# A change to a kernel

A Trainium2 kernel in Tile for eight cores. Each change is traced through the code before it is run; then its result is given, and at the end why.

## The inputs

From the reference program:

~~~python
D_MODEL = 1024
BATCH = 1
SEQ = 512
DEPTH = 2
HEAD_DIM = 64
A_GROUPS = ((128, 1), (512, 4), (2048, 16))
A_HEADS_PER_GROUP = 4
A_HEADS = A_HEADS_PER_GROUP * len(A_GROUPS)
A_WIDTH = A_HEADS * HEAD_DIM
B_HEADS = D_MODEL // HEAD_DIM
B_WIDTH = B_HEADS * HEAD_DIM
N_A = DEPTH // 2
N_B = DEPTH - N_A
D_FF = 2816
CONV_W = 3
ROPE_DIM = HEAD_DIM // 4
ROPE_THETA = 500000.0
BLK = 128
EPS = 1e-6
NEG = -1e30
kernel_name = "yoco_dilated_fox_convffn_trunk"
_drawn_inputs = setup_float32
def setup_float32(seed: int = 0) -> dict:
    key = jax.random.key(0)
    ks = jax.random.split(key, 14)
    def nrm(k, shape, fan_in):
        return jax.random.normal(k, shape, jnp.float32) * fan_in ** -0.5
    return {
        "x": jax.random.normal(ks[0], (BATCH, SEQ, D_MODEL), jnp.float32),
        "norm_gains": 1.0 + 0.05 * jax.random.normal(ks[1], (DEPTH, 4, D_MODEL), jnp.float32),
        "w_qkv_a": nrm(ks[2], (N_A, D_MODEL, 3 * A_WIDTH), D_MODEL),
        "w_o_a": nrm(ks[3], (N_A, A_WIDTH, D_MODEL), A_WIDTH),
        "w_q_b": nrm(ks[4], (N_B, D_MODEL, B_WIDTH), D_MODEL),
        "w_o_b": nrm(ks[5], (N_B, B_WIDTH, D_MODEL), B_WIDTH),
        "kv_norm": 1.0 + 0.05 * jax.random.normal(ks[6], (D_MODEL,), jnp.float32),
        "w_kvf": nrm(ks[7], (D_MODEL, 2 * B_WIDTH + B_HEADS), D_MODEL),
        "b_f": 3.0 + 0.5 * jax.random.normal(ks[8], (B_HEADS,), jnp.float32),
        "w_up": nrm(ks[9], (DEPTH, D_MODEL, 2 * D_FF), D_MODEL),
        "conv_w": nrm(ks[10], (DEPTH, CONV_W, 2 * D_FF), CONV_W),
        "conv_b": 0.01 * jax.random.normal(ks[11], (DEPTH, 2 * D_FF), jnp.float32),
        "w_down": nrm(ks[12], (DEPTH, D_FF, D_MODEL), D_FF),
    }
def setup_float32(seed=0):
    import zlib
    import numpy as np
    out = dict(_drawn_inputs(seed))
    spreads = {}
    factors = {'conv_b': 4.734}
    for name, (base, spread) in spreads.items():
        noise = np.random.default_rng([zlib.crc32(name.encode()), seed]).standard_normal(out[name].shape)
        drawn = base * np.exp(spread * noise) if base else spread * noise
        out[name] = __import__('jax').numpy.asarray(drawn.astype(out[name].dtype))
    for name, factor in factors.items():
        out[name] = (out[name] * factor).astype(out[name].dtype)
    return out
def setup_inputs():
    return {k: jnp.asarray(v).astype(jnp.bfloat16) for k, v in setup_float32(0).items()}
~~~

## The kernel

This version passes the check below. Parts that the changes do not touch are left out, as marked.

~~~python
import numpy as np
import ml_dtypes
from concourse import bass, mybir
from concourse.replica_groups import PhysicalAddress, get_dma_mask_from_physical, logical_to_physical_core_id
BF = mybir.dt.bfloat16
F32 = mybir.dt.float32
ACT = mybir.ActivationFunctionType
ALU = mybir.AluOpType
AX = mybir.AxisListType
ET = mybir.EngineType
P = 128
T = 512
H = 256
D = 1024
KC = 8
OT = 32
FF = 352
EPS = 1e-6
NEG = -1e30
GROUPS = [list(range(8))]
SUBS = ((0, 128), (128, 128), (256, 96))
def input_shard_spec():
    return {}
def _tables():
# ... lines 25 to 28 left out
    def m(q, k, g):
        d = q[:, None] - k[None, :]
        ok = (d >= 0) & (d <= 128) if g == 0 else (d >= 0) & (d % (4 if g == 1 else 16) == 0)
        return np.where(ok, 0.0, NEG)
    for par in range(2):
# ... lines 34 to 56 left out
def kernel(tc, ins, outs):
# ... lines 58 to 68 left out
    with ExitStack() as st:
        wp = st.enter_context(tc.sbuf_pool(name="wp", bufs=1))
        ps = st.enter_context(tc.psum_pool(name="ps", bufs=1))
        def psM(name, dtype=F32):
            return ps.tile([P, 512 if dtype == F32 else 1024], dtype, tag="psM", name=name, bufs=5)
        def psN(name, dtype=F32):
            return ps.tile([P, 512 if dtype == F32 else 1024], dtype, tag="psN", name=name, bufs=3)
        def after(ins, fn):
            with tc.issue_after(ins.ins):
                return fn()
        EXPSET, GELUSET = "natural_log_exp_and_others", "gelu_apprx_tanh_and_others"
        nc.scalar.preload_act_table_set(EXPSET)
        def warm(dst, n, w=512):
            for _ in range(n):
                nc.tensor.matmul(dst[:, 0:w], ident, ones[:, 0:w], start=True, stop=True, skip_group_check=True)
        def sb(shape, dtype, name):
            return wp.tile(shape, dtype, name=name)
# ... lines 86 to 96 left out
        xt_in = [wp.tile([P, D], BF, tag=f"xt{i}", name=f"x{i}") for i in range(4)]
        wqkv = wp.tile([P, KC, 9, 64], BF, tag="wqkv", name="wqkv")
        wq_src = ins["w_qkv_a"][0].rearrange("(c p) (q j f) -> p c q j f", p=P, q=9, j=4)
        def load_x(hf):
            for o in range(2):
                pp = par if o == 0 else 1 - par
                nc.sync.dma_start(out=xt_in[2 * hf + o][:], in_=xv[P * hf:P * hf + P, bass.ds(pp, 1), :].rearrange("u o d -> u (o d)"))
        load_x(0)
# ... lines 105 to 113 left out
        for hf in range(2):
            nc.sync.dma_start(out=xown[hf * OT:(hf + 1) * OT], in_=x[bass.ds(pid * OT + hf * H, OT), :])
        nc.sync.dma_start(out=maskB[:].rearrange("p a b -> p (a b)"), in_=masks_d[bass.ds(par, 1), :, 512:1536].rearrange("o p f -> p (o f)"))
        woAB = wp.tile([P, 8, D], BF, tag="big", bufs=2, name="woAB")
# ... lines 118 to 125 left out
        nc.sync.dma_start(out=cw_in[12:16], in_=ins["conv_b"].rearrange("l (h f) -> (l h) f", h=2)[:, bass.ds(pid * FF, FF)])
        dep_on = [None]
        def late_dma(**kw):
            d = nc.sync.dma_start(**kw)
            if dep_on[0] is not None:
                tc.add_manual_dep(d.ins, dep_on[0].ins.name, mybir.DependencyInfo(mybir.DependencyClass.Sync, mybir.DependencyReason.DATA), reason="defer")
            return d
        wup = [sb([P, KC, 2, FF], BF, f"wup{l}") for l in range(2)]
        wdn = [sb([P, 3, D], BF, f"wdn{l}") for l in range(2)]
        def load_up(l):
            src = ins["w_up"][l].rearrange("(c p) (g f) -> p c g f", p=P, g=2)
            for k in range(0, KC, 4):
                for g in range(2):
                    late_dma(out=wup[l][:, k:k + 4, g], in_=src[:, k:k + 4, g, bass.ds(pid * FF, FF)])
        def load_down(l):
            for s, (o, n) in enumerate(SUBS):
                late_dma(out=wdn[l][0:n, s], in_=ins["w_down"][l][bass.ds(pid * FF + o, n), :])
        wk = sb([P, KC, P], BF, "wk")
# ... lines 144 to 148 left out
        wob = wp.tile([P, 8, D], BF, tag="big", bufs=2, name="wob")
        def load_layer1():
            late_dma(out=sel[:], in_=sel_d[bass.ds(pid, 1)].rearrange("o p f -> p (o f)"))
            kvf = ins["w_kvf"].rearrange("(c p) f -> p c f", p=P)
            late_dma(out=wf[:], in_=kvf[:, :, 2 * D:2 * D + 16])
            late_dma(out=wk[:], in_=kvf[:, :, bass.ds(pid * P, P)])
            late_dma(out=wq[:], in_=ins["w_q_b"][0].rearrange("(c p) f -> p c f", p=P)[:, :, bass.ds(pid * P, P)])
            late_dma(out=wv[:], in_=kvf[:, :, bass.ds(pid * P + D, P)])
            late_dma(out=bf_in[:], in_=ins["b_f"].rearrange("(p o) -> p o", o=1))
        def load_wob():
            late_dma(out=wob[:], in_=ins["w_o_b"][0].rearrange("(c p) f -> p c f", p=P))
# ... lines 160 to 164 left out
        def gain_row(l, n):
            i = (l * 4 + n) * 8
            return gt[:, i:i + 8]
        sqj = sb([P, D], BF, "sqj")
        xT = [wp.tile([P, KC, P], BF, tag=f"xT{i}", name=f"xT{i}") for i in range(4)]
# ... lines 170 to 175 left out
        QKT = [sb([P, 2, P], BF, f"QKT{hf}") for hf in range(2)]
        QKT2 = [sb([P, 2, P], BF, f"QKT2{hf}") for hf in range(2)]
        KO = [sb([64, P], BF, f"KO{hf}") for hf in range(2)]
        SA = [sb([P, 8, 2, 16], BF, f"SA{hf}") for hf in range(2)]
        RA = [sb([P, 8, 2, 16], BF, f"RA{hf}") for hf in range(2)]
        PT0 = [wp.tile([P, 4 + 4 * hf, P], BF, tag="PT", bufs=2, name=f"PT0{hf}") for hf in range(2)]
        h = [sb([P, KC, OT], F32, f"h{hf}") for hf in range(2)]
        for hf in range(2):
            nc.gpsimd.memset(SA[hf][64:128], 0.0)
        def x_transpose(i):
            pt = psN(f"pt{i}", BF)
            for k in range(KC):
                nc.tensor.transpose(pt[:, k * P:(k + 1) * P], xt_in[i][:, k * P:(k + 1) * P], ident)
            nc.vector.tensor_copy(xT[i][:].rearrange("p k t -> p (k t)"), pt[:])
        def x_square(hf, o):
            nc.scalar.activation(sqj[:], xt_in[2 * hf + o][:], ACT.Square, accum_out=ssq0[hf][:, o:o + 1])
        def x_rstd(hf):
            nc.scalar.activation(rstd0[hf][:], ssq0[hf][:], ACT.Ln, bias=epst[:], scale=1.0 / D)
            nc.scalar.activation(rstd0[hf][:], rstd0[hf][:], ACT.Exp, scale=-0.5)
        def fold_qkv(k):
            nc.vector.tensor_scalar(wqkv[:, k], wqkv[:, k], gt[:, k:k + 1], None, ALU.mult)
        pqk, pqv, pqo = {}, {}, {}
        def mm_qk(hf, k):
            nc.tensor.matmul(pqk[hf][:, 0:384], xT[2 * hf][:, k, :], wqkv[:, k, 0:6, :], start=(k == 0), stop=(k == KC - 1))
        def mm_v(hf, k):
            nc.tensor.matmul(pqv[hf][:, 0:192], xT[2 * hf][:, k, :], wqkv[:, k, 6:9, :], start=(k == 0), stop=(k == KC - 1))
        def mm_oth(hf, k):
            nc.tensor.matmul(pqo[hf][:, 0:128], xT[2 * hf + 1][:, k, :], wqkv[:, k, 3:7:3, :], start=(k == 0), stop=(k == KC - 1))
        def evac_qk(hf):
            nc.scalar.activation(qk[hf][:].rearrange("p a b -> p (a b)"), pqk[hf][:, 0:384], ACT.Copy, scale=rstd0[hf][:, 0:1])
        def evac_v(hf):
            nc.scalar.activation(v0[hf][:].rearrange("p a b -> p (a b)"), pqv[hf][:, 0:192], ACT.Copy, scale=rstd0[hf][:, 0:1])
        def evac_oth(hf):
            nc.vector.tensor_scalar(ko[hf][:, 0], pqo[hf][:, 0:64], rstd0[hf][:, 1:2], None, ALU.mult)
            nc.vector.tensor_scalar(vo[hf][:], pqo[hf][:, 64:128], rstd0[hf][:, 1:2], None, ALU.mult)
        def rope_apply(eng, r, i, n, name):
            t1 = sb([P, n, 16], F32, f"t1_{name}")
            t2 = sb([P, n, 16], F32, f"t2_{name}")
            def tab(a, b, c):
                return rope[:, i, a, b:c].unsqueeze(1).to_broadcast([P, n, c - b])
            eng.tensor_tensor(t1[:], r, tab(0, 0, 16), ALU.mult)
            eng.tensor_tensor(t2[:, :, 0:8], r[:, :, 8:16], tab(1, 0, 8), ALU.mult)
            eng.tensor_tensor(t2[:, :, 8:16], r[:, :, 0:8], tab(1, 8, 16), ALU.mult)
            eng.tensor_tensor(r, t1[:], t2[:], ALU.add)
        Ss = {}
        def s_masks(hf):
            mk, w = (maskA, 256) if hf == 0 else (maskB, 512)
            Ss[hf] = [psM(f"S{hf}{i}") for i in range(2)]
            mf = mk[:].rearrange("p a b -> p (a b)")
            for i in (1, 0):
                nc.tensor.matmul(Ss[hf][i][:, 0:w], ident, mf[:, i * w:(i + 1) * w], start=True, stop=False)
        def qk_transpose(hf):
            pt = psN(f"ptq{hf}", BF)
            p2 = psN(f"ptk{hf}", BF)
            nc.tensor.transpose(pt[:, 0:128], qk[hf][:, 0:2, :].rearrange("p a b -> p (a b)"), ident)
            nc.tensor.transpose(pt[:, 128:256], qk[hf][:, 3:5, :].rearrange("p a b -> p (a b)"), ident)
            nc.tensor.transpose(p2[64:128, 0:128], qk[hf][:, 2, :], ident)
            nc.tensor.transpose(p2[64:128, 128:256], qk[hf][:, 5, :], ident)
            nc.tensor.transpose(p2[0:64, 256:384], ko[hf][:, 0, :], ident)
            nc.scalar.copy(QKT[hf][:, 0:2].rearrange("p a b -> p (a b)"), pt[:, 0:256])
            nc.vector.tensor_copy(QKT2[hf][64:128].rearrange("p a b -> p (a b)"), p2[64:128, 0:256])
            nc.vector.tensor_copy(KO[hf][:], p2[0:64, 256:384])
        def s_qk(hf):
            S0, S1 = Ss[hf]
            n = hf + 1
            mms = []
            for g, Q in enumerate((QKT, QKT2)):
                for b in range(n):
                    mms.append((S1[:, (g * n + b) * P:(g * n + b + 1) * P], Q[hf][64:128, 0], Q[b][64:128, 1]))
            for i, a in enumerate(mms):
                nc.tensor.matmul(*a, start=False, stop=(i == len(mms) - 1))
            mms = []
            for b in range(n):
                mms.append((S0[:, 2 * b * P:(2 * b + 1) * P], QKT[hf][0:64, 0], QKT[b][0:64, 1]))
                mms.append((S0[:, (2 * b + 1) * P:(2 * b + 2) * P], QKT[hf][0:64, 0], KO[b][:]))
            for i, a in enumerate(mms):
                nc.tensor.matmul(*a, start=False, stop=(i == len(mms) - 1))
        nm0, pe0, L0, dg0 = {}, {}, {}, {}
        def a_max(hf):
            w = 256 * (hf + 1)
            nm = nm0[hf] = wp.tile([P, 4], F32, tag="nm", bufs=4, name=f"nma{hf}")
            nc.vector.reduce_max(nm[:, 0:1], Ss[hf][1][:, 0:w], axis=AX.X)
            nc.vector.reduce_max(nm[:, 1:2], Ss[hf][0][:, 0:w], axis=AX.X)
            nc.vector.tensor_scalar(nm[:, 2:3], nm[:, 0:1], nm[:, 1:2], -0.125, ALU.max, ALU.mult)
        def a_exp(hf, between=None):
            w = 256 * (hf + 1)
            pe = pe0[hf] = wp.tile([P, 1024], BF, tag="pe", bufs=3, name=f"pea{hf}")
            L = L0[hf] = wp.tile([P, 2], F32, tag="L", bufs=4, name=f"La{hf}")
            for i in (1, 0):
                nc.scalar.activation(pe[:, i * w:(i + 1) * w], Ss[hf][i][:, 0:w], ACT.Exp, bias=nm0[hf][:, 2:3], scale=0.125, accum_out=L[:, i:i + 1])
                if i == 1 and between is not None:
                    between()
        def a_diag(hf):
            L = L0[hf]
            nc.vector.tensor_tensor(L[:, 0:1], L[:, 0:1], L[:, 1:2], ALU.add)
            nc.vector.reciprocal(L[:, 0:1], L[:, 0:1])
            dg = dg0[hf] = wp.tile([P, P], BF, tag="dg", bufs=6, name=f"dga{hf}")
            nc.vector.tensor_scalar(dg[:], ident, L[:, 0:1], None, ALU.mult)
        def a_pT(hf):
            n = 2 * (hf + 1)
            for half in range(2):
                pT = psN(f"pTa{hf}{half}")
                for b in range(n):
                    bb = half * n + b
                    nc.tensor.matmul(pT[:, b * P:(b + 1) * P], pe0[hf][:, bb * P:(bb + 1) * P], dg0[hf][:], start=True, stop=True)
                (nc.vector.tensor_copy if half == 0 else nc.scalar.copy)(PT0[hf][:, half * n:(half + 1) * n], pT[:, 0:n * P].rearrange("p (b q) -> p b q", b=n))
        def a_pv(hf):
            O = psN(f"O{hf}")
            n = hf + 1
            for b in range(n):
                nc.tensor.matmul(O[0:64, 0:P], v0[b][:, 0, :], PT0[hf][:, 2 * b, :], start=(b == 0), stop=False, skip_group_check=True)
                nc.tensor.matmul(O[0:64, 0:P], vo[b][:], PT0[hf][:, 2 * b + 1, :], start=False, stop=(b == n - 1), skip_group_check=True)
            for b in range(n):
                nc.tensor.matmul(O[64:128, 0:P], v0[b][:, 1, :], PT0[hf][:, 2 * n + b, :], start=(b == 0), stop=(b == n - 1), skip_group_check=True)
            for b in range(n):
                nc.tensor.matmul(O[0:64, P:2 * P], v0[b][:, 2, :], PT0[hf][:, 3 * n + b, :], start=(b == 0), stop=(b == n - 1), skip_group_check=True)
            nc.vector.tensor_copy(SA[hf][:, :, 0, :], O[:, 0:P].rearrange("p (s u) -> p s u", s=8))
            return nc.vector.tensor_copy(SA[hf][0:64, :, 1, :], O[0:64, P:2 * P].rearrange("p (s u) -> p s u", s=8))
        class Exchange:
            def __init__(self, hf, items, **kw):
                self.dsts = [d for d, _ in items]
                with tc.collective(replica_groups=GROUPS, shared_outs=self.dsts, sems=len(items), stream=f"half{hf}") as cc:
                    self.cc, self.sems = cc, cc.sems
                    self.incs = [cc.remote_dma_broadcast_einops(d, s, remote_sem=cc.sems[n], **kw) for n, (d, s) in enumerate(items)]
            def wait(self):
                for sem, inc, d in zip(self.sems, self.incs, self.dsts):
                    self.cc.wait_inc(sem, inc, acquire=[d])
        A2A = dict(rearrange="R p S f -> S p R f")
        GATHER = dict(repeat="R p f -> S p R f")
        def a_send(hf):
            return Exchange(hf, [(RA[hf][:].rearrange("p r a f -> p r (a f)"), SA[hf][:].rearrange("p s a f -> p s (a f)"))], **A2A)
        def mix0(hf):
            mix = psN(f"mixa{hf}")
            for m in range(KC):
                for jj in range(4):
                    for a, w in ((0, woA), (1, woB)):
                        rhs = RA[hf][:, 2 * jj:2 * jj + 2, a, :].rearrange("p r u -> p u r")
                        mm = nc.tensor.matmul(mix[:, m * OT:(m + 1) * OT], w[:, jj, m * P:(m + 1) * P], rhs, start=(jj == 0 and a == 0), stop=(jj == 3 and a == 1))
            return mix, mm
        def square_of(src, name):
            sq = wp.tile([P, KC, OT], BF, tag="sq", bufs=3, name=f"sq{name}")
            nc.scalar.activation(sq[:], src, ACT.Square)
            return sq
        def rstd_from(sq, name):
            pm = psN(f"pm{name}")
            for k in range(KC):
                nc.tensor.matmul(pm[:, 0:OT], onesD[:], sq[:, k, :], start=(k == 0), stop=(k == KC - 1))
            r = wp.tile([P, OT], F32, tag="rstd", bufs=4, name=f"rs{name}")
            nc.scalar.activation(r[:], pm[:, 0:OT], ACT.Ln, bias=epst[:])
            return r, nc.scalar.activation(r[:], r[:], ACT.Exp, scale=-0.5)
        XT, R2 = {}, {}
        r2_exp = {}
        hb_last = {}
        def bc(row, ks=slice(0, KC)):
            return row[:, ks].unsqueeze(2).to_broadcast([P, ks.stop - ks.start, OT])
        def rb(r, n):
            return r[:].unsqueeze(1).to_broadcast([P, n, OT])
        halves = (slice(0, 4), slice(4, 8))
        def gather(hf, hb, name):
            XT[hf] = [wp.tile([P, 8, 4 * OT], BF, tag=f"XT{hf}{q}", bufs=1, name=f"XT{name}{q}") for q in range(2)]
            return Exchange(hf, [(XT[hf][q][:], hb[:, ks].rearrange("p k t -> p (k t)")) for q, ks in enumerate(halves)], **GATHER)
        class AddGather:
            def __init__(self, src, hf, l, n, name, g2=None):
                self.src = src[:, 0:H].rearrange("p (k t) -> p k t", k=KC)
                self.hf, self.l, self.n, self.name, self.g2 = hf, l, n, name, g2
                self.hb = wp.tile([P, KC, OT], BF, tag="hb", bufs=3, name=f"hb{name}")
                self.mg = wp.tile([P, KC, OT], F32, tag="mg", bufs=2, name=f"mg{name}")
                if g2 is not None:
                    self.g12 = wp.tile([P, KC], F32, tag="g12", bufs=2, name=f"g12{name}")
                    self.base = wp.tile([P, KC, OT], F32, tag="hg", bufs=2, name=f"hg{name}")
                    self.acc = wp.tile([P, KC, OT], F32, tag="mgg", bufs=2, name=f"mgg{name}")
                    nc.gpsimd.tensor_tensor(self.g12[:], gain_row(l, n), gain_row(*g2), ALU.mult)
                    nc.gpsimd.tensor_tensor(self.base[:], h[hf][:], bc(gain_row(*g2)), ALU.mult)
                else:
                    self.base, self.acc, self.g12 = h[hf], self.mg, gain_row(l, n)
            def square(self):
                self.sq = square_of(self.src, self.name)
                nc.vector.tensor_tensor(self.acc[:], self.src, bc(self.g12), ALU.mult)
            def rstd(self):
                self.r, _ = rstd_from(self.sq, self.name)
            def send(self):
                hf, hb, acc = self.hf, self.hb, self.acc
                for q, ks in enumerate(halves):
                    nc.vector.tensor_tensor(acc[:, ks], acc[:, ks], rb(self.r, 4), ALU.mult)
                    hb_last[hf] = nc.vector.tensor_tensor(hb[:, ks], self.base[:, ks], acc[:, ks], ALU.add)
                self.ex = gather(hf, hb, self.name)
            def update(self):
                hf, mg = self.hf, self.mg
                if self.g2 is not None:
                    nc.vector.tensor_tensor(mg[:], self.src, bc(gain_row(self.l, self.n)), ALU.mult)
                    nc.vector.tensor_tensor(mg[:], mg[:], rb(self.r, KC), ALU.mult)
                eng = nc.vector if self.g2 is not None else nc.gpsimd
                eng.tensor_tensor(h[hf][:], h[hf][:], mg[:], ALU.add)
                self.sq2 = square_of((h[hf] if self.g2 is not None else self.hb)[:], self.name + "n")
            def send_r2(self):
                hf = self.hf
                R = R2[hf] = wp.tile([P, 8, OT], F32, tag=f"R2{hf}", bufs=1, name=f"R2{self.name}")
                r2, r2_exp[hf] = rstd_from(self.sq2, self.name + "n")
                self.ex2 = Exchange(hf, [(R[:], r2[:])], **GATHER)
            def all_but_r2(self):
                self.square()
                self.rstd()
                self.send()
                self.update()
        def r2v(hf):
            return R2[hf][:].rearrange("p r t -> p (r t)")
        def xt_k(hf, k):
            return XT[hf][k // 4][:, :, (k % 4) * OT:(k % 4 + 1) * OT]
        cwt = sb([P, 3, 16], F32, "cwt")
        dgc = [sb([P, 2, 3, P], BF, f"dgc{l}") for l in range(2)]
        def conv_consts():
            pcw = psN("pcw", BF)
            for s, (o, n) in enumerate(SUBS):
                nc.tensor.transpose(pcw[0:n, s * 16:(s + 1) * 16], cw_in[:, o:o + n], ident[0:16, 0:16])
            nc.vector.tensor_copy(cwt[:].rearrange("p a b -> p (a b)")[0:96], pcw[0:96, 0:48])
            nc.vector.tensor_copy(cwt[:].rearrange("p a b -> p (a b)")[96:128, 0:32], pcw[96:128, 0:32])
        def conv_diags(l):
            n = SUBS[2][1]
            for hf in range(2):
                for jx in range(3):
                    i = (l * 3 + jx) * 2 + hf
                    nc.vector.tensor_scalar(dgc[l][0:n, hf, jx, 0:n], ident[0:n, 0:n], cwt[0:n, 2, i:i + 1], None, ALU.mult)
        pus, ap_t, gels = {}, {}, {}
        G = {}
        gi = [None]
        def up(l, hf, sx, half, ks=range(KC)):
            o, n = SUBS[sx]
            key = (hf, sx, half)
            if ks[0] == 0:
                pus[key] = psM(f"pu{l}{hf}{sx}{half}")
            for k in ks:
                mm = nc.tensor.matmul(pus[key][0:n, 0:H], wup[l][:, k, half, o:o + n], xt_k(hf, k), start=(k == 0), stop=(k == KC - 1))
            return mm
        tap = {}
        def conv1(l, hf, sx, half):
            o, n = SUBS[sx]
            cw = [cwt[0:n, sx, (l * 3 + jx) * 2 + half:(l * 3 + jx) * 2 + half + 1] for jx in range(3)]
            nm = f"{l}{hf}{sx}{half}"
            if hf == 0:
                ap_t[sx, half] = wp.tile([P, T + 2], BF, tag=f"ap{sx}{half}", name=f"ap{nm}")
                nc.gpsimd.memset(ap_t[sx, half][:, 0:2], 0.0)
            if (sx, half) == (0, 0):
                G[hf] = wp.tile([P, 3, H], BF, tag=f"G{hf}", name=f"G{l}{hf}")
            t0, t1 = hf * H, (hf + 1) * H
            ap = ap_t[sx, half]
            nc.vector.tensor_tensor(ap[0:n, 2 + t0:2 + t1], pus[hf, sx, half][0:n, 0:H], r2v(hf)[0:n], ALU.mult)
            if sx == 2:
                pc = psM(f"pc{nm}")
                for jx in range(3):
                    nc.tensor.matmul(pc[0:n, 0:H], dgc[l][0:n, half, jx, 0:n], ap[0:n, t0 + jx:t1 + jx], start=(jx == 0), stop=(jx == 2))
                tap[hf, sx, half] = pc
            else:
                ts = tap[hf, sx, half] = [wp.tile([P, H], BF, tag=f"cv{i}", bufs=3, name=f"cv{nm}{i}") for i in range(3)]
                for jx in (2, 1, 0):
                    src = ap[0:n, jx + t0:jx + t1]
                    if jx == 0:
                        nc.vector.tensor_scalar(ts[jx][0:n], src, cw[jx], None, ALU.mult)
                    else:
                        nc.scalar.activation(ts[jx][0:n], src, ACT.Copy, scale=cw[jx])
        def conv2(l, hf, sx, half):
            o, n = SUBS[sx]
            cb = cwt[0:n, sx, 12 + l * 2 + half:13 + l * 2 + half]
            t = tap[hf, sx, half]
            if sx < 2:
                a, b, c = t
                nc.vector.tensor_tensor(c[0:n], c[0:n], b[0:n], ALU.add)
                nc.vector.tensor_tensor(c[0:n], c[0:n], a[0:n], ALU.add)
                t = c
            if half == 0:
                gels[hf, sx] = wp.tile([P, H], BF, tag="gel", bufs=4, name=f"gel{l}{hf}{sx}")
                gi[0] = nc.scalar.activation(gels[hf, sx][0:n], t[0:n, 0:H], ACT.Gelu_apprx_tanh, bias=cb)
            else:
                nc.vector.scalar_tensor_tensor(G[hf][0:n, sx], t[0:n, 0:H], cb, gels[hf, sx][0:n], ALU.add, ALU.mult)
        CH = 2
        SR, RR, pds = {}, {}, {}
        def rs_alloc(l, hf):
            SR[hf] = [wp.tile([P, 8, 8 // CH, OT], BF, tag=f"SR{hf}", bufs=CH, name=f"SR{l}{hf}{c}") for c in range(CH)]
            RR[hf] = [wp.tile([P, 8, 8 // CH * OT], BF, tag=f"RR{hf}", bufs=CH, name=f"RR{l}{hf}{c}") for c in range(CH)]
        def down(l, hf, m, sxs=(0, 1, 2), w=2):
            if sxs[0] == 0:
                pds[hf, m] = psM(f"pd{l}{hf}{m}")
            pd = pds[hf, m]
            for i in range(w):
                for sx in sxs:
                    n = SUBS[sx][1]
                    nc.tensor.matmul(pd[:, i * H:(i + 1) * H], wdn[l][0:n, sx, (m + i) * P:(m + i + 1) * P], G[hf][0:n, sx], start=(sx == 0), stop=(sx == 2))
            if sxs[-1] == 2:
                c, mi = divmod(m, 8 // CH)
                dst = SR[hf][c][:, :, mi:mi + w, :]
                src = pd[:, 0:w * H].rearrange("p (m s t) -> p s m t", m=w, s=8)
                if (m // w) % 2 == 0:
                    return nc.vector.tensor_copy(dst, src)
                return nc.scalar.copy(dst, src)
        def rs(hf):
            return Exchange(hf, [(RR[hf][c][:], SR[hf][c][:].rearrange("p s m t -> p s (m t)")) for c in range(len(SR[hf]))], **A2A)
        def rs_sum(l, hf):
            f = psN(f"f{l}{hf}")
            w = 8 // CH * OT
            for c in range(CH):
                for r in range(8):
                    nc.tensor.matmul(f[:, c * w:(c + 1) * w], ident, RR[hf][c][:, r, :], start=(r == 0), stop=(r == 7), skip_group_check=True)
            return f
        def ffn(l, ag, mixb, pre, mid):
            seq = [(hf, sx, half) for hf in range(2) for sx in range(3) for half in range(2)]
            def u(i):
                up(l, *seq[i])
            def c1(i):
                conv1(l, *seq[i])
            def c2(i):
                conv2(l, *seq[i])
            for q in range(2):
                for half in range(2):
                    up(l, 0, 0, half, range(4 * q, 4 * q + 4))
                if q == 0:
                    ag[0].send_r2()
            u(2)
            ag[0].ex2.wait()
            mixb()
            ag[1].square()
            u(3)
            ag[1].rstd()
            c1(0)
            ag[1].send()
            c1(1)
            ag[1].update()
            u(4)
            ag[1].ex.wait()
            c1(2)
            u(5)
            ag[1].send_r2()
            after(r2_exp[1], lambda: nc.scalar.preload_act_table_set(GELUSET))
            pre()
            c2(0)
            c1(3)
            c2(1)
            u(6)
            ag[1].ex2.wait()
            c1(4)
            c2(2)
            u(7)
            c1(5)
            c2(3)
            c2(4)
            u(8)
            c1(6)
            c2(5)
            u(9)
            c1(7)
            c2(6)
            u(10)
            c1(8)
            c2(7)
            rs_alloc(l, 0)
            rs_alloc(l, 1)
            down(l, 0, 0)
            c1(9)
            down(l, 0, 2)
            c2(8)
            c1(10)
            down(l, 0, 4)
            c2(9)
            down(l, 0, 6)
            rsA = rs(0)
            c2(10)
            after(gi[0], lambda: nc.scalar.preload_act_table_set(EXPSET))
            u(11)
            mid("d0")
            rsA.wait()
            down(l, 1, 0, (0, 1), 1)
            down(l, 1, 1, (0, 1), 1)
            c1(11)
            mid("d1")
            c2(11)
            mid("d2")
            down(l, 1, 0, (2,), 1)
            down(l, 1, 1, (2,), 1)
            mid("d3")
            down(l, 1, 2)
            down(l, 1, 4)
            mid("d4")
            down(l, 1, 6)
            return rs(1)
        K1 = sb([P, T], BF, "K1")
        Q1 = sb([P, T], BF, "Q1")
        VT = [sb([P, H], BF, f"VT{hf}") for hf in range(2)]
# ... lines 561 to 564 left out
        SB = [sb([P, 8, OT], BF, f"SB{hf}") for hf in range(2)]
        RB = [sb([P, 8, OT], BF, f"RB{hf}") for hf in range(2)]
        pk, pq1, pv1, pf = {}, {}, {}, {}
        def proj(dst, w, hf, ks, n=P):
            for k in ks:
                mm = nc.tensor.matmul(dst[0:n, 0:H], w[:, k, :], xt_k(hf, k), start=(k == 0), stop=(k == KC - 1))
            return mm
        def qkv1(hf, send):
            pf[hf], pk[hf], pq1[hf], pv1[hf] = (psM(f"{n}{hf}") for n in ("pf", "pk", "pq1", "pv1"))
            for q in range(2):
                ks = range(4 * q, 4 * q + 4)
                proj(pf[hf], wf, hf, ks, 16)
                mm = proj(pk[hf], wk, hf, ks)
                if q == 0:
                    send()
                proj(pq1[hf], wq, hf, ks)
            proj(pv1[hf], wv, hf, range(KC))
            return mm
        def forget(hf):
            ts = slice(hf * H, (hf + 1) * H)
            nc.vector.tensor_tensor(fz[hf][:], pf[hf][0:16, 0:H], r2v(hf)[0:16], ALU.mult)
            nc.scalar.activation(fa[hf][:], fz[hf][:], ACT.Abs, bias=bfc[:])
            nc.scalar.activation(fa[hf][:], fa[hf][:], ACT.Exp, scale=-1.0)
            nc.scalar.activation(fa[hf][:], fa[hf][:], ACT.Ln, bias=1.0)
            nc.vector.tensor_tensor(K1[:, ts], pk[hf][:, 0:H], r2v(hf), ALU.mult)
            nc.vector.tensor_scalar(fm[hf][:], fz[hf][:], bfc[:], 0.0, ALU.add, ALU.min)
            nc.vector.tensor_tensor(Q1[:, ts], pq1[hf][:, 0:H], r2v(hf), ALU.mult)
            init = 0.0 if hf == 0 else fc[0][:, H - 1:H]
            nc.vector.tensor_tensor_scan(fc[hf][:], fm[hf][:], fa[hf][:], init, ALU.add, ALU.subtract)
            nc.vector.tensor_copy(crow[0:16, ts], fc[hf][:])
            nc.vector.tensor_tensor(crow[32:48, ts], fc[hf][:], crow[0:16, ts], ALU.subtract)
            nc.vector.tensor_tensor(VT[hf][:], pv1[hf][:, 0:H], r2v(hf), ALU.mult)
        def v_transpose(hf):
            pvt = psN(f"pvt{hf}", BF)
            for i in range(2):
                nc.tensor.transpose(pvt[:, i * P:(i + 1) * P], VT[hf][:, i * P:(i + 1) * P], ident)
            nc.scalar.copy(V1[:, 2 * hf:2 * hf + 2].rearrange("p i d -> p (i d)"), pvt[:, 0:H])
        Sx, nmx, pex, Lx, dgx, PTx, o1 = {}, {}, {}, {}, {}, {}, {}
        def sA(i):
            W = (i + 1) * P
            if i == 0:
                Sx[0] = [S[:, 256:384] for S in Sx[1]]
            else:
                Sx[i] = [psM(f"S1{i}{hd}") for hd in range(2)]
            for hd in range(2):
# ... lines 610 to 615 left out
        def sS(i):
            W = (i + 1) * P
            for hd in range(2):
                nc.tensor.matmul(Sx[i][hd][:, 0:W], sel[:, hd * P:(hd + 1) * P], crow[:, 0:W], start=False, stop=(i != 1))
        def sB(i):
            W = (i + 1) * P
            nm = wp.tile([P, 4], F32, tag="nm", bufs=4, name=f"nmb{i}")
            for hd in range(2):
                nc.vector.reduce_max(nm[:, hd:hd + 1], Sx[i][hd][:, 0:W], axis=AX.X)
            nc.vector.tensor_scalar(nm[:, 0:2], nm[:, 0:2], -0.125, None, ALU.mult)
            nmx[i] = nm
        def sX(i):
            W = (i + 1) * P
            nm = nmx[i]
            pe = wp.tile([P, 2, 512], BF, tag="pe", bufs=3, name=f"peb{i}")
            L = wp.tile([P, 2], F32, tag="L", bufs=4, name=f"Lb{i}")
            for hd in range(2):
                nc.scalar.activation(pe[:, hd, 0:W], Sx[i][hd][:, 0:W], ACT.Exp, bias=nm[:, hd:hd + 1], scale=0.125, accum_out=L[:, hd:hd + 1])
            pex[i], Lx[i] = pe, L
        def sC(i):
            nc.vector.reciprocal(Lx[i][:], Lx[i][:])
            dgx[i] = []
            for hd in range(2):
                dg = wp.tile([P, P], BF, tag="dg", bufs=6, name=f"dgb{i}{hd}")
                nc.vector.tensor_scalar(dg[:], ident, Lx[i][:, hd:hd + 1], None, ALU.mult)
                dgx[i].append(dg)
        def sD(tiles):
            blocks = [(i, b) for i in tiles for b in range(i + 1)]
            PT = wp.tile([P, 2, 4, P], BF, tag="PT", bufs=2, name=f"PT{tiles[0]}")
            for i in tiles:
                PTx[i] = PT[:, :, 2:3] if i == 0 else PT
            for hd in range(2):
                pT = psM(f"pTc{tiles[0]}{hd}")
                for n, (i, b) in enumerate(blocks):
                    nc.tensor.matmul(pT[:, n * P:(n + 1) * P], pex[i][:, hd, b * P:(b + 1) * P], dgx[i][hd][:], start=True, stop=True)
                nb = len(blocks)
                (nc.vector.tensor_copy if hd == 0 else nc.scalar.copy)(PT[:, hd, 0:nb], pT[:, 0:nb * P].rearrange("p (b q) -> p b q", b=nb))
        def sE(tiles):
            hf = tiles[0] // 2
            if hf not in o1:
                o1[hf] = psN(f"o1{hf}")
            for i in tiles:
                c = (i % 2) * P
                for hd in range(2):
                    for b in range(i + 1):
                        nc.tensor.matmul(o1[hf][hd * 64:(hd + 1) * 64, c:c + P], V1[:, b, hd * 64:(hd + 1) * 64], PTx[i][:, hd, b, :],
                                         start=(b == 0), stop=(b == i), skip_group_check=True)
            c0, n = min(tiles) % 2, len(tiles)
            return nc.vector.tensor_copy(SB[hf][:, 4 * c0:4 * c0 + 4 * n, :], o1[hf][:, c0 * P:(c0 + n) * P].rearrange("p (s t) -> p s t", t=OT))
        def mix1(hf):
            mix = psN(f"mixb{hf}")
            for m in range(KC):
                for r in range(8):
                    mm = nc.tensor.matmul(mix[:, m * OT:(m + 1) * OT], wob[:, r, m * P:(m + 1) * P], RB[hf][:, r, :], start=(r == 0), stop=(r == 7))
            return mix
        def b_send(hf):
            return Exchange(hf, [(RB[hf][:], SB[hf][:])], **A2A)
        with tc.manual_schedule(engines={ET.PE, ET.DVE, ET.Activation}):
            pg = psN("pg", BF)
            nc.tensor.transpose(pg[:, 0:72], gains_in[:], ident[0:72, 0:72])
            nc.vector.tensor_copy(gt[:], pg[:, 0:72])
            x_transpose(0)
            x_transpose(1)
            for k in range(KC):
                fold_qkv(k)
            x_square(0, 0)
            x_square(0, 1)
            x_rstd(0)
            for hf in range(2):
                pqk[hf], pqv[hf], pqo[hf] = psM(f"pqk{hf}"), psM(f"pqv{hf}"), psM(f"pqo{hf}")
                if hf == 0:
                    for k in range(KC):
                        mm_oth(0, k)
                        mm_qk(0, k)
# ... lines 690 to 696 left out
            x_transpose(2)
            qk_transpose(0)
            x_square(1, 0)
            s_qk(0)
# ... lines 701 to 703 left out
            for k in range(KC):
                mm_qk(1, k)
            px = psN("px", BF)
            for k in range(KC):
                nc.tensor.transpose(px[:, k * 64:(k + 1) * 64], xown[:, k * P:(k + 1) * P], ident[0:64, 0:64])
            pxv = px[:, 0:512].rearrange("p (k f t) -> p k f t", k=8, f=2)
            for hf in range(2):
                nc.vector.tensor_copy(h[hf][:], pxv[:, :, hf])
            x_square(1, 1)
            x_rstd(1)
            a_diag(0)
            for k in range(KC):
                mm_oth(1, k)
            a_pT(0)
            evac_qk(1)
            for k in range(KC):
                mm_v(1, k)
            a_last = a_pv(0)
            xa = a_send(0)
            evac_oth(1)
            rope_apply(nc.gpsimd, ko[1][:, :, 0:16], 3, 1, "o1")
            rope_apply(nc.vector, qk[1][:, :, 0:16], 2, 6, "q1")
            evac_v(1)
            s_masks(1)
            qk_transpose(1)
            s_qk(1)
            xa.wait()
            conv_consts()
            a_max(1)
            mix, _ = mix0(0)
            ag = {0: AddGather(mix, 0, 0, 1, "m0a", (0, 2))}
            a_exp(1, ag[0].square)
            ag[0].rstd()
            a_diag(1)
            ag[0].send()
            a_pT(1)
            ag[0].update()
            a_pv(1)
            xa = a_send(1)
            ag[0].ex.wait()
            dep_on[0] = a_last
            load_up(0)
            conv_diags(0)
            def mixb0():
                xa.wait()
                mix, _ = mix0(1)
                ag[1] = AddGather(mix, 1, 0, 1, "m0b", (0, 2))
            def pre0():
                dep_on[0] = hb_last[1]
                load_down(0)
                load_layer1()
                load_wob()
            def fold1(ws):
                for w in ws:
                    for k in range(KC):
                        g = gain_row(1, 0) if w is wq else gt[:, 64:72]
                        nc.vector.tensor_scalar(w[:, k], w[:, k], g[:, k:k + 1], None, ALU.mult)
            def ffn_sum(l, hf, n, name):
                f = rs_sum(l, hf)
                ag[hf] = AddGather(f, hf, l, n, name)
                ag[hf].square()
            def mid0(at):
                if at == "d2":
                    ffn_sum(0, 0, 3, "e0a")
                elif at == "d3":
                    ag[0].rstd()
                    ag[0].send()
                elif at == "d4":
                    ag[0].update()
                    fold1([wf, wk])
            rsB = ffn(0, ag, mixb0, pre0, mid0)
# ... lines 775 to 796 left out
            ag[1].ex.wait()
            dep_on[0] = qkv1(1, ag[1].send_r2)
            load_up(1)
            load_down(1)
# ... lines 801 to 815 left out
            xb.wait()
            mix = mix1(0)
            ag[0] = AddGather(mix, 0, 1, 1, "m1a", (1, 2))
            ag[0].square()
            sX(2)
# ... lines 821 to 831 left out
            oall = {1: wp.tile([OT, 2, 8, 512], BF, tag="big", bufs=2, name="oall1")}
            for r in range(8):
                nc.vector.memset(oall[1][:, :, r], 0.0)
            def mixb1():
                xb.wait()
                mix = mix1(1)
                ag[1] = AddGather(mix, 1, 1, 1, "m1b", (1, 2))
            orow = {0: wp.tile([OT, D], BF, tag="xt0", name="orowA")}
            tail = wp.tile([OT, 2, D], F32, tag="wqkv", name="tail")
            htok, fg = tail[:, 0], tail[:, 1]
            grow = wp.tile([OT, D], BF, tag="xt2", name="grow")
            fin = {}
            def pre1():
                nc.scalar.dma_start(out=grow[:], in_=ins["norm_gains"][1, 3:4, :].to_broadcast([OT, D]))
            def mid1(at):
                if at == "d0":
                    hb2 = wp.tile([P, KC, OT], BF, tag="hb", bufs=3, name="hb2")
                    nc.gpsimd.tensor_copy(hb2[:], h[1][:])
                    ph = psN("ph", BF)
                    for k in range(KC):
                        nc.tensor.transpose(ph[0:OT, k * P:(k + 1) * P], hb2[:, k, :], ident)
                    nc.scalar.copy(htok, ph[0:OT, :])
                elif at == "d2":
# ... lines 855 to 857 left out
                    fin["mg"] = wp.tile([P, KC, OT], F32, tag="mg", bufs=2, name="mgfa")
                    nc.vector.tensor_tensor(fin["mg"][:], fin["src"], bc(gain_row(1, 3)), ALU.mult)
                elif at == "d3":
                    r, _ = rstd_from(fin["sq"], "fa")
                    mg = fin["mg"]
                    hb = fin["hb"] = wp.tile([P, KC, OT], BF, tag="hb", bufs=3, name="hbfa")
                    nc.vector.tensor_tensor(mg[:], mg[:], rb(r, KC), ALU.mult)
                    nc.vector.tensor_tensor(hb[:], h[0][:], mg[:], ALU.add)
                elif at == "d4":
                    po = psN("po", BF)
                    for k in range(KC):
                        nc.tensor.transpose(po[0:OT, k * P:(k + 1) * P], fin["hb"][:, k, :], ident)
# ... lines 870 to 886 left out
        oall[0] = wp.tile([OT, 8, D], BF, tag="big", bufs=2, name="oall0")
# ... lines 888 to 910 left out
        orow[1] = wp.tile([OT, 2, 512], BF, tag="xt3", name="orowB")
        for q in range(2):
            cs = slice(q * 512, (q + 1) * 512)
            nc.vector.scalar_tensor_tensor(orow[1][:, q], fg[:, cs], rf[:], htok[:, cs], ALU.mult, ALU.add)
        to_root([orow[1][:, q] for q in range(2)], [oall[1][:, q] for q in range(2)])
        for q in range(2):
            nc.sync.dma_start(out=out[0, H:T].rearrange("(r p) d -> p r d", r=8)[:, :, q * 512:(q + 1) * 512], in_=oall[1][:, q])
~~~

## The check

Each version is built for the chip and then run in the instruction-level simulator with its race detector on. The run must end, and the outputs must be finite and agree with the reference within bounds. A version can fail by a data race, a semaphore race, a deadlock, NaN or inf, wrong values, a read of memory that it has not written, or a refusal by the build. The simulator fills memory that was never written with NaN and refuses most reads of bytes that still belong to an earlier tile. Tile gives a tile its slot at its first write; tiles of one tag take their slots in the order in which the code first writes them, while other ready work may be reordered; a deadlock over slots is found when the kernel is built.

## Change 1, to the kernel above

~~~diff
--- before.py
+++ after.py
@@ -224,8 +224,9 @@
             mf = mk[:].rearrange("p a b -> p (a b)")
             for i in (1, 0):
                 nc.tensor.matmul(Ss[hf][i][:, 0:w], ident, mf[:, i * w:(i + 1) * w], start=True, stop=False)
-        def qk_transpose(hf):
+        def qk_transpose(hf, wn=0):
             pt = psN(f"ptq{hf}", BF)
+            warm(psN(f"scr{hf}"), wn)
             p2 = psN(f"ptk{hf}", BF)
             nc.tensor.transpose(pt[:, 0:128], qk[hf][:, 0:2, :].rearrange("p a b -> p (a b)"), ident)
             nc.tensor.transpose(pt[:, 128:256], qk[hf][:, 3:5, :].rearrange("p a b -> p (a b)"), ident)
@@ -271,10 +272,12 @@
             nc.vector.reciprocal(L[:, 0:1], L[:, 0:1])
             dg = dg0[hf] = wp.tile([P, P], BF, tag="dg", bufs=6, name=f"dga{hf}")
             nc.vector.tensor_scalar(dg[:], ident, L[:, 0:1], None, ALU.mult)
-        def a_pT(hf):
+        def a_pT(hf, wn=0):
             n = 2 * (hf + 1)
             for half in range(2):
                 pT = psN(f"pTa{hf}{half}")
+                if half == 0:
+                    warm(pT, wn)
                 for b in range(n):
                     bb = half * n + b
                     nc.tensor.matmul(pT[:, b * P:(b + 1) * P], pe0[hf][:, bb * P:(bb + 1) * P], dg0[hf][:], start=True, stop=True)
@@ -304,8 +307,9 @@
         GATHER = dict(repeat="R p f -> S p R f")
         def a_send(hf):
             return Exchange(hf, [(RA[hf][:].rearrange("p r a f -> p r (a f)"), SA[hf][:].rearrange("p s a f -> p s (a f)"))], **A2A)
-        def mix0(hf):
+        def mix0(hf, wn=0):
             mix = psN(f"mixa{hf}")
+            warm(mix, wn)
             for m in range(KC):
                 for jj in range(4):
                     for a, w in ((0, woA), (1, woB)):
@@ -398,11 +402,12 @@
         pus, ap_t, gels = {}, {}, {}
         G = {}
         gi = [None]
-        def up(l, hf, sx, half, ks=range(KC)):
+        def up(l, hf, sx, half, ks=range(KC), wn=0):
             o, n = SUBS[sx]
             key = (hf, sx, half)
             if ks[0] == 0:
                 pus[key] = psM(f"pu{l}{hf}{sx}{half}")
+                warm(pus[key], wn)
             for k in ks:
                 mm = nc.tensor.matmul(pus[key][0:n, 0:H], wup[l][:, k, half, o:o + n], xt_k(hf, k), start=(k == 0), stop=(k == KC - 1))
             return mm
@@ -485,28 +490,28 @@
                 conv2(l, *seq[i])
             for q in range(2):
                 for half in range(2):
-                    up(l, 0, 0, half, range(4 * q, 4 * q + 4))
+                    up(l, 0, 0, half, range(4 * q, 4 * q + 4), 8 if q == half == 0 else 0)
                 if q == 0:
                     ag[0].send_r2()
             u(2)
             ag[0].ex2.wait()
+            c1(0)
+            c1(1)
             mixb()
             ag[1].square()
             u(3)
             ag[1].rstd()
-            c1(0)
             ag[1].send()
-            c1(1)
+            c1(2)
+            u(4)
             ag[1].update()
-            u(4)
             ag[1].ex.wait()
-            c1(2)
+            c1(3)
             u(5)
             ag[1].send_r2()
             after(r2_exp[1], lambda: nc.scalar.preload_act_table_set(GELUSET))
             pre()
             c2(0)
-            c1(3)
             c2(1)
             u(6)
             ag[1].ex2.wait()
@@ -662,8 +667,9 @@
                                          start=(b == 0), stop=(b == i), skip_group_check=True)
             c0, n = min(tiles) % 2, len(tiles)
             return nc.vector.tensor_copy(SB[hf][:, 4 * c0:4 * c0 + 4 * n, :], o1[hf][:, c0 * P:(c0 + n) * P].rearrange("p (s t) -> p s t", t=OT))
-        def mix1(hf):
+        def mix1(hf, wn=0):
             mix = psN(f"mixb{hf}")
+            warm(mix, wn)
             for m in range(KC):
                 for r in range(8):
                     mm = nc.tensor.matmul(mix[:, m * OT:(m + 1) * OT], wob[:, r, m * P:(m + 1) * P], RB[hf][:, r, :], start=(r == 0), stop=(r == 7))
@@ -725,18 +731,18 @@
             rope_apply(nc.vector, qk[1][:, :, 0:16], 2, 6, "q1")
             evac_v(1)
             s_masks(1)
-            qk_transpose(1)
+            qk_transpose(1, 3)
             s_qk(1)
             xa.wait()
             conv_consts()
             a_max(1)
-            mix, _ = mix0(0)
+            mix, _ = mix0(0, 2)
             ag = {0: AddGather(mix, 0, 0, 1, "m0a", (0, 2))}
             a_exp(1, ag[0].square)
             ag[0].rstd()
             a_diag(1)
             ag[0].send()
-            a_pT(1)
+            a_pT(1, 6)
             ag[0].update()
             a_pv(1)
             xa = a_send(1)
@@ -749,7 +755,7 @@
                 mix, _ = mix0(1)
                 ag[1] = AddGather(mix, 1, 0, 1, "m0b", (0, 2))
             def pre0():
-                dep_on[0] = hb_last[1]
+                dep_on[0] = r2_exp[1]
                 load_down(0)
                 load_layer1()
                 load_wob()
~~~

### Trace

1. The hunks in order.
 - `qk_transpose(hf, wn=0)`: makes a new psN tile `scr{hf}` and runs `warm` on it (PE writes, 512 fp32 columns, one bank).
 - `a_pT(hf, wn=0)`: for half 0, `warm(pT, wn)` into the psN tile that the real products then use.
 - `mix0(hf, wn=0)`: `warm(mix, wn)` into the psN tile `mixa{hf}`.
 - `up(..., wn=0)`: `warm(pus[key], wn)` into a psM tile, only when `ks[0] == 0`.
 - `ffn`: passes 8 warm matmuls to the first `up`. It moves `c1(0)`, `c1(1)` ahead of `mixb()`, `c1(2)` ahead of `u(4)`, `u(4)` ahead of `update`, and `c1(3)` ahead of `u(5)`, `send_r2` and `c2(0)`. Tags touched: `cv0..cv2`, `ap`, `G0`, psM.
 - `mix1(hf, wn=0)`: warm with a default of 0; no printed call gives it a count.
 - Call sites: `qk_transpose(1, 3)`, `mix0(0, 2)`, `a_pT(1, 6)`.
 - `pre0`: `dep_on[0] = r2_exp[1]` in place of `hb_last[1]`.

2. Legality of the warm matmuls. `nc.tensor.matmul(dst[:, 0:w], ident, ones[:, 0:w], start=True, stop=True, skip_group_check=True)` with w = 512 writes 512 × 4 = 2048 bytes. The Trainium skill's PSUM page gives a bank 2 KiB per partition and limits one matmul output to one bank, so this fits exactly. Every destination is an F32 tile of 512 columns. The definitions of `ident` and `ones` are in left-out lines; `warm` itself is unchanged.

3. `scr{hf}`. For hf = 0, wn = 0, so the loop makes no trip; the tile is never written and takes no slot. For hf = 1, three matmuls write `scr1` and nothing reads it. Does it starve psN, with 3 slots? First writes come in the order `scr1`, `ptq1`, `ptk1`. `scr1` has no accessor after the warm matmuls, while earlier psN tiles are read by copies issued earlier on DVE or ACT. No cycle arises here.

4. Does warm data leak into a result? In `a_pT(1, 6)` half 0, n = 4, and the products cover columns 0 to 511, each with `start=True`. In `mix0(0, 2)` the products cover m·32 for m = 0..7, that is 0 to 255, and `self.src = src[:, 0:H]` reads just those. In `up`, half 0 of sx 0 has n = 128 and columns 0 to 255; `conv1` reads `[0:n, 0:H]`. Each first product carries start, which the PSUM page says overwrites while clearing the bits of the bank. The warm groups are already stopped, so no open group loses bits.

5. `8 if q == half == 0 else 0` gives 8 only at q = 0, half = 0. At q = 1, `ks[0]` is 4, so no new tile and no warm. The partial sum of the first half is not cleared.

6. Early `c1(0)` and `c1(1)`: are their operands ready? `conv1` reads `pus[0,0,0]`, `pus[0,0,1]` and `r2v(0)`. The products for k = 0..7 are issued by the q loop, and `ag[0].ex2.wait()` stands directly above. For these two the move is sound.

7. Now the slots of the `cv` tags. `conv1` with sx < 2 makes `[wp.tile([P, H], BF, tag=f"cv{i}", bufs=3, ...) for i in range(3)]`, one tile of each of `cv0`, `cv1`, `cv2`, each tag having 3 slots. By `seq`, index 0 is (0,0,0), 1 is (0,0,1), 2 is (0,1,0), 3 is (0,1,1). All four have sx < 2, so each takes one slot per tag.

8. Before the change, the order was c1(0), c1(1), c1(2), then c2(0), then c1(3). At most 3 tiles of a tag were live before c2(0), which equals the 3 slots.

9. After the change the order is c1(0), c1(1), c1(2), c1(3), then `u(5)`, `send_r2`, the GELU preload, `pre()`, and only then c2(0). By hand for tag `cv2`: c1(0) takes slot 0, c1(1) slot 1, c1(2) slot 2. c1(3) needs a fourth slot. The oldest tile, that of c1(0), still has its accessors ahead: c2(0) runs `nc.vector.tensor_tensor(c[0:n], c[0:n], b[0:n], ALU.add)`, the second add with `a`, and the `Gelu_apprx_tanh` activation reading `t = c`. Tiles of c1(1) wait for c2(1), later still.

10. Could the scheduler run c2(0) ahead of c1(3)? `ffn(0, ...)` is called inside `with tc.manual_schedule(engines={ET.PE, ET.DVE, ET.Activation})`, so DVE and ACT keep the written order. In c1(3), jx = 2 comes first: `nc.scalar.activation(ts[jx][0:n], src, ACT.Copy, scale=cw[jx])` on ACT writes the fourth `cv2` tile. It needs the slot whose last reader is the gelu of c2(0), which is behind it on ACT. That is a cycle on ACT alone.

11. DVE shows the same for `cv0`: c1(3)'s `nc.vector.tensor_scalar(ts[jx][0:n], ...)` needs the slot of c1(0)'s `a`, read by the second add of c2(0), behind it on DVE. Does any other line free a slot? The tiles are reached only through `tap[hf, sx, half]`, which `conv2` alone reads, and `bufs=3` is not raised in the diff. No release can come earlier.

12. psM at the same point: `pus` of 0 to 5 pass through 5 slots, and c1(0) to c1(2) have read three of them before `u(5)`. That tag is not the blockage.

13. `dep_on[0] = r2_exp[1]`: `ag[1].send_r2()` sets it through `rstd_from` before `pre()` runs, so the name exists in time. The loads into `wdn0`, `wk`, `wq`, `wv` only start later; their readers follow through Tile's dependencies. This place closes.

14. Weighing: the warm matmuls and the load dependency hold up. The fourth tile of `cv0` and of `cv2` before c2(0) needs a slot that only a later instruction of the same in-order engine can release. That is certain on every schedule and is met in the first layer's `ffn`, when slots are assigned. The forecast is a deadlock, found at the build.

Verdict before the run: it deadlocks (chance of passing: 3 in 100).

### Result

The version deadlocked.

~~~text
concourse.bass_interp.DeadlockException: Deadlock detected!
Tile ap1000_1688 (needed by I-1689, InstMemset from kernel.py::421) is waiting for a slot of tag 'ap00' of pool 'wp' (bufs=1); all of that tag's slots are held by ap0000_667.
Tile ap1001_1698 (needed by I-1699, InstMemset from kernel.py::421) is waiting for a slot of tag 'ap01' of pool 'wp' (bufs=1); all of that tag's slots are held by ap0001_677.
Tile ap1010_1814 (needed by I-1815, InstMemset from kernel.py::421) is waiting for a slot of tag 'ap10' of pool 'wp' (bufs=1); all of that tag's slots are held by ap0010_793.
Tile ap1011_1839 (needed by I-1840, InstMemset from kernel.py::421) is waiting for a slot of tag 'ap11' of pool 'wp' (bufs=1); all of that tag's slots are held by ap0011_818.
Tile ap1020_1892 (needed by I-1893, InstMemset from kernel.py::421) is waiting for a slot of tag 'ap20' of pool 'wp' (bufs=1); all of that tag's slots are held by ap0020_880.
Tile ap1021_1912 (needed by I-1913, InstMemset from kernel.py::421) is waiting for a slot of tag 'ap21' of pool 'wp' (bufs=1); all of that tag's slots are held by ap0021_900.
Tile cv00112_823 (needed by I-824, InstActivation from kernel.py::439) is waiting for a slot of tag 'cv2' of pool 'wp' (bufs=3); all of that tag's slots are held by cv00002_673, cv00012_682, cv00102_798.
Tile cv00110_821 (needed by I-826, InstTensorScalarPtr from kernel.py::437) is waiting for a slot of tag 'cv0' of pool 'wp' (bufs=3); all of that tag's slots are held by cv00000_671, cv00010_680, cv00100_796.
If the tiles on a line above must be live at the same time, raise bufs= for their tag or give some of them another tag.
Core 0, ins I-825, InstActivation from kernel.py::439 deadlocked waiting for instruction I-824, InstActivation from kernel.py::439 to start in instruction I-825
Core 0, ins I-847, InstActivation from kernel.py::328 deadlocked waiting for instruction I-825, InstActivation from kernel.py::439 to start in instruction I-847
[cut]
~~~

## Trying a fix

Steps 7 to 11 found it: `cv00112_823` and `cv00110_821` are c1(3)'s tiles, blocked at kernel.py::439 and ::437 by the three tiles of c1(0), c1(1) and c1(2). Putting c2(0) before c1(3) frees a slot without more SBUF; the other moves stay.

~~~diff
--- before.py
+++ after.py
@@ -507,5 +507,4 @@
             ag[1].update()
             ag[1].ex.wait()
-            c1(3)
             u(5)
             ag[1].send_r2()
@@ -513,4 +512,5 @@
             pre()
             c2(0)
+            c1(3)
             c2(1)
             u(6)
~~~

c2(0) now ends the last reads of the c1(0) tiles before c1(3) writes the fourth set, so three slots per `cv` tag suffice in both layers. The five psM slots hold, since c1(0) and c1(1) have read theirs before u(5). The `ap` lines should vanish, as they wait on the first layer. The risk left is a fault hidden behind the deadlock, in the warm writes, the `scr1` tile or the `r2_exp[1]` dependency; none shows in the printed code. Chance of passing: 90 in 100.

The patched version passed the check.

The run confirms that three slots per `cv` tag suffice once `c1(3)` follows `c2(0)`; the patched version was not run on a chip. The patch cures the fault. It gives up one part of the change: `c1(3)` no longer stands ahead of `u(5)`, `send_r2` and `c2(0)`. Raising `bufs=3` to 4 for the `cv` tags would be another place, which no run tested. The warm matmuls passed only together with the rest.

## Why change 1 failed

A tile waits at its first write for a slot of its tag, and an engine under `manual_schedule` keeps the written order, so the last reader that would free the slot must not stand behind the write that needs it on such an engine, nor wait for that write through other engines. The rule comes from the message together with the code. Before the change, `c2(0)` stood ahead of `c1(3)`, and that protected the same lines.

On a chip. The build stops while the instructions are being ordered, so no program exists and nothing reaches a chip.

The trace in hindsight. Steps 7 to 11 decided it, and they hold. The message lists `cv2` and `cv0` but not `cv1`, whose activation I-825 is held behind I-824. Step 2 rests on left-out definitions of `ident` and `ones`. The warm matmuls and the new `dep_on[0]`, closed in steps 3 to 5 and 13, are not among the printed slot waits, and the patched version passed with both left in place.

To carry over. When calls that allocate from a tag are moved ahead of the calls that last read its tiles, count the tiles live at the same time per tag against `bufs`, and see whether the freeing reader stands behind the new first write on an engine whose written order is kept, or waits for that write through another engine.
